# A change to a kernel

A Trainium2 kernel in Tile. Each change is traced through the code before it is run; then its result is given, and at the end why.

## The inputs

From the reference program:

~~~python
D_MODEL = 1024
BATCH = 1
SEQ = 2048
DEPTH = 1
N_META = 16
HEAD_DIM = 64
N_HEADS = D_MODEL // HEAD_DIM
N_KV_HEADS = N_HEADS // 4
GQA_GROUP = N_HEADS // N_KV_HEADS
WINDOW = 128
ATTN_BLOCK = 128
ROPE_THETA = 500000.0
ROPE_DIM = HEAD_DIM // 4
ML_HEADS = 4
ML_V_DIM = D_MODEL // ML_HEADS
ML_QK_DIM = ML_V_DIM // 2
ML_CHUNK = 64
CONV_WIDTH = 4
RMS_EPS = 1e-6
LN_EPS = 1e-6
NEG_BIG = -1e30
ATTN_WIDTH = N_HEADS * HEAD_DIM
KV_WIDTH = N_KV_HEADS * HEAD_DIM
ML_QK_WIDTH = ML_HEADS * ML_QK_DIM
ML_WIDTH = ML_HEADS * ML_V_DIM
SPLIT_SIZES = (ATTN_WIDTH, KV_WIDTH, KV_WIDTH, ATTN_WIDTH,
               2 * ML_QK_WIDTH, ML_WIDTH, ML_HEADS, ML_HEADS, ML_WIDTH, ML_WIDTH,
               D_MODEL, D_MODEL)
IN_WIDTH = sum(SPLIT_SIZES)
SPLIT_POINTS = tuple(int(c) for c in np.cumsum(SPLIT_SIZES)[:-1])
kernel_name = "hybrid_swa_sink_mlstm_gated_merge"
_drawn_inputs = setup_inputs
def setup_inputs(seed: int = 0) -> dict:
    key = jax.random.key(seed)
    ks = jax.random.split(key, 16)
    nrm = jax.random.normal
    x = nrm(ks[0], (BATCH, SEQ, D_MODEL), jnp.float32)
    meta_tokens = nrm(ks[1], (N_META, D_MODEL), jnp.float32)
    norm_pre = 1.0 + 0.01 * nrm(ks[2], (DEPTH, D_MODEL), jnp.float32)
    w_in = nrm(ks[3], (DEPTH, D_MODEL, IN_WIDTH), jnp.float32) * D_MODEL ** -0.5
    attn_sinks = 0.5 * nrm(ks[4], (DEPTH, N_HEADS), jnp.float32)
    conv_w = nrm(ks[5], (DEPTH, CONV_WIDTH, 2 * ML_QK_WIDTH), jnp.float32) * CONV_WIDTH ** -0.5
    conv_b = 0.01 * nrm(ks[6], (DEPTH, 2 * ML_QK_WIDTH), jnp.float32)
    i_bias = 0.1 * nrm(ks[7], (DEPTH, ML_HEADS), jnp.float32)
    f_bias = 3.0 + 3.0 * jax.random.uniform(ks[8], (DEPTH, ML_HEADS), jnp.float32)
    mlstm_gate_bias = jnp.concatenate([i_bias, f_bias], axis=-1)
    mlstm_head_norm = 1.0 + 0.01 * nrm(ks[9], (DEPTH, ML_WIDTH), jnp.float32)
    w_attn_out = nrm(ks[10], (DEPTH, ATTN_WIDTH, D_MODEL), jnp.float32) * ATTN_WIDTH ** -0.5
    w_mlstm_out = nrm(ks[11], (DEPTH, ML_WIDTH, D_MODEL), jnp.float32) * ML_WIDTH ** -0.5
    w_out = nrm(ks[12], (DEPTH, D_MODEL, D_MODEL), jnp.float32) * D_MODEL ** -0.5
    norm_post = 1.0 + 0.01 * nrm(ks[13], (DEPTH, D_MODEL), jnp.float32)
    return {"x": x, "meta_tokens": meta_tokens, "norm_pre": norm_pre, "w_in": w_in,
            "attn_sinks": attn_sinks, "conv_w": conv_w, "conv_b": conv_b,
            "mlstm_gate_bias": mlstm_gate_bias, "mlstm_head_norm": mlstm_head_norm,
            "w_attn_out": w_attn_out, "w_mlstm_out": w_mlstm_out, "w_out": w_out,
            "norm_post": norm_post}
def setup_inputs(seed=0):
    import zlib
    import numpy as np
    out = dict(_drawn_inputs(seed))
    spreads = {}
    factors = {'norm_pre': 3.849,
     'attn_sinks': 64.0,
     'conv_b': 64.0,
     'mlstm_head_norm': 51.111,
     'norm_post': 43.069}
    for name, (base, spread) in spreads.items():
        noise = np.random.default_rng([zlib.crc32(name.encode()), seed]).standard_normal(out[name].shape)
        drawn = base * np.exp(spread * noise) if base else spread * noise
        out[name] = __import__('jax').numpy.asarray(drawn.astype(out[name].dtype))
    for name, factor in factors.items():
        out[name] = (out[name] * factor).astype(out[name].dtype)
    return out
~~~

## The kernel

This version passes the check below. Parts that the changes do not touch are left out, as marked.

~~~python
from contextlib import ExitStack
import numpy as np
import concourse.bass as bass
import concourse.tile as tile
from concourse import mybir
from concourse._compat import with_exitstack
F32 = mybir.dt.float32
R = mybir.dt.float32r
BF = mybir.dt.bfloat16
I32 = mybir.dt.int32
AF = mybir.ActivationFunctionType
ALU = mybir.AluOpType
PSUM = bass.MemoryType.PSUM
DRAM = bass.MemoryType.DRAM
D = 1024
SEQ = 2048
NM = 16
KT = D // 128
NB = SEQ // 128
SB = 512
NH = 16
NG = 4
HD = 64
MH = 4
MV = 256
VW = MV + 2
EPS = 1e-6
HALF_BLOCKS = 8
# ... lines 29 to 32 left out
SBH = HALF_BLOCKS * 128 // SB
# ... lines 34 to 38 left out
SPLIT_LEAD = 2
C_Q, C_K, C_V, C_AZ, C_MQK, C_MV, C_I, C_F, C_O, C_MZ, C_GA, C_GM = (
# ... lines 41 to 43 left out
def _plan():
# ... lines 45 to 52 left out
    def fblock(tiles):
        plan.append(("F", tiles, sum((ft[t] for t in tiles), [])))
    def tg(g):
        cols = _r(C_Q + 256 * g, 256) + _r(C_K + 64 * g, 64) + _r(C_V + 64 * g, 64)
        if g == 0:
            cols += _r(C_I, 8)
        plan.append(("A", g, cols))
    def th(h):
# ... lines 61 to 77 stand in the diff
    tt, stt, ts = V.tensor_tensor, V.scalar_tensor_tensor, V.tensor_scalar
    def pool(name, bufs=1, space=None, es=ctx):
        kw = {} if space is None else {"space": space}
# ... lines 81 to 95 stand in the diff
    G.memset(mh_t, -0.5)
    ones_t = ctile("ones", [128, 128])
    V.memset(ones_t, 1.0)
    S.activation(ctile("act0", [128, 1]), ones_t[:, 0:1], AF.Square)
    def raw_loads(tiles, t0):
        for k in range(KT):
            nc.sync.dma_start(out=tiles[k], in_=xT[k, :, t0:t0 + SB])
    gpre_t = ctile("gpre", [128, KT])
    ident_t = ctile("ident", [128, 128])
    sink_t = ctile("sinks", [128, NH])
    negs_t = ctile("negs", [128, NH])
    cw_t = ctile("cw", [128, KT, 4])
    cb_t = ctile("cb", [128, KT])
    gb_t = ctile("gb", [128, 8])
    hn_t = ctile("hn", [128, KT])
# ... lines 111 to 114 left out
        for t, src in ((ident_t, ident), (rope_t, rope)):
            nc.sync.dma_start(out=t, in_=src)
    def late_consts():
        for t, src in ((sink_t, negs.partition_broadcast(128)), (bm_t, bmask), (sel_t, sel),
                       (gb_t, gbias.partition_broadcast(128)), (cw_t, cw), (cb_t, cb), (hn_t, hnorm)):
            nc.sync.dma_start(out=t, in_=src)
        ts(negs_t, sink_t, -1.0, None, ALU.mult)
    um_t = ctile("um", [128, 128])
    G.affine_select(um_t, ones_t, pattern=[[1, 128]], compare_op=ALU.is_gt, fill=0.0, base=0, channel_multiplier=-1)
    um_t = um_t.bitcast(I32)
    big_t = ctile("big", [128, 1])
    G.memset(big_t, BIG)
# ... lines 127 to 142 stand in the diff
            seq[0] += 1
# ... lines 144 to 152 stand in the diff
            his.append(hi)
            los.append(lo)
            if first:
                each(k, 1)
        return his, los
# ... lines 158 to 164 left out
    kcar = [ctile(f"kcar{g}", [128, 2, 128], R) for g in range(NG)]
    vcar = [ctile(f"vcar{g}", [128, 2, HD], R) for g in range(NG)]
    mcar = ctile("mcar", [1, MH])
    V.memset(mcar, 0.0)
# ... lines 169 to 175 stand in the diff
            kw = {} if bufs is None else {"bufs": bufs}
            return wk.tile(shape, dt, name=name, **kw)
        def meta_tokens():
            mss = wt("mss", [128, 2], bufs=1)
            for i in range(2):
                xs = stage.tile([128, SB], F32, name="xs")
# ... lines 182 to 190 left out
            mps = ps_p.tile([128, SB], F32, name="pj")
# ... lines 192 to 195 left out
        def meta_proj(wh, wl, c0, n, dst):
            ps = ps_a.tile([128, SB], F32, name="acc")
            i = 0
            for k in range(KT):
                for w in (wh[k], wl[k]):
                    T.matmul(ps[0:48, :n], lhsT=um[:, k, :], rhs=w[:, c0:c0 + n],
                             start=(i == 0), stop=(i == 2 * KT - 1))
                    i += 1
            tmp = stage.tile([128, SB], F32, name="xs")
            S.copy(tmp[:NM, :n], ps[32:32 + NM, :n])
            tt(dst, ps[0:NM, :n], tmp[:NM, :n], ALU.add)
        def apply_rope(view, pos, nh, p):
            c = rope_t[:p, pos:pos + 1, 0:16].broadcast_to([p, nh, 16])
            sn = rope_t[:p, pos:pos + 1, 16:24].broadcast_to([p, nh, 8])
            sp = rope_t[:p, pos:pos + 1, 24:32].broadcast_to([p, nh, 8])
            a = wt("ropa", [128, 6, 16], bufs=1)
            b = wt("ropb", [128, 6, 16], bufs=1)
            G.tensor_tensor(a[:p, :nh], view[:, :, 0:16], c, ALU.mult)
            G.tensor_tensor(b[:p, :nh, 0:8], view[:, :, 8:16], sn, ALU.mult)
            G.tensor_tensor(b[:p, :nh, 8:16], view[:, :, 0:8], sp, ALU.mult)
# ... lines 216 to 221 stand in the diff
        def slot():
            clock[0] += 1
            if queue and clock[0] >= clock[1] and clock[0] % SLOTS == CHAIN_PHASE:
                spawn(queue.pop(0))
                clock[1] = clock[0] + ATT_SLOTS
            for ch in list(active):
                if ch[0] <= clock[0]:
                    try:
                        ch[0] = clock[0] + next(ch[1])
                    except StopIteration:
                        active.remove(ch)
        def drain(all_=False):
            while queue or (all_ and active):
                slot()
        GTs = [None] * NHALF
        def gates(c, gt_raw, nb):
            n = nb * 4
            bi = gb_t[:, 0:4].rearrange("p (a h) -> p a h", a=1).broadcast_to([128, nb, 4])
            bf_ = gb_t[:, 4:8].rearrange("p (a h) -> p a h", a=1).broadcast_to([128, nb, 4])
            def gtile(nm):
# ... lines 242 to 248 stand in the diff
            tt(e, e, ff, ALU.min)
            S.activation(e, e, AF.Exp)
            ts(d, e, 2.0, None, ALU.add)
            V.reciprocal(d, d)
            tt(w, e, d, ALU.mult)
            tt(w2_, w, w, ALU.mult)
# ... lines 255 to 264 left out
            sc = stage.tile([128, SB], F32, name="xs")
            lr = sc[:n, 0:256]
            V.tensor_copy(lr, tr[:n, 0:256])
            X = stage.tile([128, SB], F32, name="xs").rearrange("p (a t) -> p a t", a=4)[:n]
# ... lines 269 to 274 left out
            t2 = ps_t.tile([128, SB], F32, name="tr")
# ... lines 276 to 286 left out
            t2 = ps_t.tile([128, SB], F32, name="tr")
# ... lines 288 to 300 left out
            t3 = ps_t.tile([128, SB], F32, name="tr")
# ... lines 302 to 314 left out
            kv = stage.tile([128, SB], F32, name="xs")[:NM, 0:200]
# ... lines 316 to 328 left out
        def attn_front(g, b, ps, rs=None):
            def put(dst, src):
                if rs is None:
                    S.copy(dst, src)
                else:
                    S.activation(dst, src, AF.Copy, scale=rs)
            qkv = wt("qkv", [128, 384], bufs=8)
            put(qkv[:, 0:320], ps[:, 0:320])
# ... lines 337 to 343 stand in the diff
            stt(vt[:, 1], ps[:, 320:384], 1.0 if rs is None else rs, f(vt)[:, 0], ALU.mult, ALU.subtract)
            return attn_block(g, b, qkv, vt, vp, last)
        def attn_block(g, b, qkv, vt, vp, last):
            tr = ps_t.tile([128, SB], F32, name="tr")
            for i in range(3):
                T.transpose(out=tr[:, 128 * i:128 * i + 128], in_=qkv[:, 128 * i:128 * i + 128], identity=ident_t)
# ... lines 350 to 359 left out
            if b > 0:
                src = f(kcar[g]) if b % HALF_BLOCKS == 0 else f(kring[0])[:, :, 144:272]
# ... lines 362 to 366 left out
            P = wt("P", [128, 4, 144], bufs=1)
            mn = wt("mn", [128, 16])
            c0 = 0 if b > 0 else 128
            for pr in range(2):
# ... lines 371 to 383 left out
                for pa in range(2):
                    S.activation(P[:, 2 * pa + pr], sp[:, pa, 128:272], AF.Exp, bias=mn[:, 2 * pr + pa:2 * pr + pa + 1],
                                 scale=-1.0, accum_out=mn[:, 4 + 2 * pr + pa:5 + 2 * pr + pa])
# ... lines 387 to 403 left out
            pc = wt("pc", [128, 2, 4, 128], R, bufs=1)
# ... lines 405 to 407 left out
            if b > 0:
                pp = wt("pp", [128, 2, 4, 128], R, bufs=1)
# ... lines 410 to 426 left out
            for i, (l, r) in enumerate(ops):
                T.matmul(acc, lhsT=l, rhs=r.rearrange("p s q -> p (s q)"), start=(i == 0), stop=(i == len(ops) - 1))
            bs = stage.tile([128, SB], F32, name="xs")[0:64]
            S.copy(bs, acc[64:128])
            ao = wt("ao", [128, 2, 128], bufs=1)
            aov = ao.rearrange("p a q -> p (a q)")
# ... lines 433 to 438 stand in the diff
            th = stage.tile([128, SB], F32, name="xs")
            S.activation(th[:, :n], acc[:, :n], AF.Tanh, scale=0.5)
            stt(dst, th[:, :n], 1.0, acc[:, :n], ALU.add, ALU.mult)
        def conv_sb(kind, h, ps, dst):
            tix = h if kind == "q" else 4 + h
            raw = wt("raw", [128, SB + 3], bufs=1)
            G.tensor_copy(raw[:, 0:3], halo[tix])
            S.copy(raw[:, 3:], ps)
            acc = stage.tile([128, SB], F32, name="xs")
            S.activation(acc, ps, AF.Identity, bias=cb_t[:, tix:tix + 1], scale=cw_t[:, tix, 3:4])
            G.tensor_copy(halo[tix], raw[:, SB:SB + 3])
            conv_silu(acc, raw, dst, tix, SB)
# ... lines 451 to 457 stand in the diff
            G.memset(raw, 0.0)
            for i in range(2):
                T.transpose(out=tr[:, 32 * i:32 * i + NM], in_=qk[:, 128 * i:128 * i + 128],
                            identity=ident_t[:NM, :NM])
                V.tensor_copy(raw[:, i, 3:], tr[:, 32 * i:32 * i + NM])
                V.tensor_copy(halo[4 * i + h], raw[:, i, NM:NM + 3])
            acc = wt("caccm", [128, NM], bufs=1)
            S.activation(acc, raw[:, 1, 3:], AF.Identity, bias=cb_t[:, 4 + h:5 + h], scale=cw_t[:, 4 + h, 3:4])
            km = wt("kTm", [128, NM], bufs=1)
            conv_silu(acc, raw[:, 1], km, 4 + h, NM)
            kmeta[0] = km
        def mlstm_meta(h, wh, wl, GT):
            v1 = stage.tile([128, SB], F32, name="xs")[:NM, 0:MV + 1]
# ... lines 471 to 475 left out
            kw = stage.tile([128, SB], F32, name="xs")[:NM, 0:128]
# ... lines 477 to 492 left out
        def mlstm_block(h, b, j, ps, qT, kT, GT, mrep):
            v1 = wt("v1", [128, 2, VW], R, bufs=3)
# ... lines 495 to 501 left out
        def mlstm_chain(h, b, j, v1, tho, qT, kT, GT, mrep):
# ... lines 503 to 519 left out
            dws = wt("dws", [128, 2, 2, 128], R)
# ... lines 521 to 543 left out
            th = ps_t.tile([128, SB], F32, name="tr")
# ... lines 545 to 549 left out
        def token_scales(c, s):
            ss = wt("ss", [128, 2, 4])
            r0 = c * HALF_BLOCKS * 128 + s * SB
            rs = wt("rs", [128, 2, 4], bufs=4)
            rsn[s] = rs
            for i in range(4):
                for j in range(2):
                    xs = stage.tile([128, SB], F32, name="xs")
# ... lines 558 to 562 left out
        def raw_first():
            tiles = [wt("P", [128, 4, 144], bufs=1).rearrange("p s q -> p (s q)")]
            tiles += [wt("pmb", [128, 4, 128], bufs=1).rearrange("p s q -> p (s q)")]
            tiles += [wt("v1", [128, 2, VW], bufs=3).rearrange("p a n -> p (a n)") for _ in range(3)]
            tiles += [wt("qs", [128, 2, 2, 128], bufs=1).rearrange("p a b q -> p (a b q)")]
            tiles += [wt("dws", [128, 2, 2, 128]).rearrange("p a b q -> p (a b q)") for _ in range(2)]
            return [t[:, 0:SB] for t in tiles]
        ssum = [None]
        def unscaled(s, k):
            src = raw_x[s][k]
            un = units.tile([128, 2, SB], R, name="un")
# ... lines 574 to 576 left out
                sq = stage.tile([128, SB], F32, name="xs")
# ... lines 578 to 586 left out
        def first_scales():
            ps = ps_a.tile([128, SB], F32, name="acc")
            for i in range(4):
                T.matmul(ps[:, i:i + 1], lhsT=ssum[0][:, 128 * i:128 * i + 128], rhs=ones_t[:, 0:1],
                         start=True, stop=True)
            rs = wt("rs", [128, 2, 4], bufs=4)
# ... lines 593 to 609 stand in the diff
                            in_=rs[:, 1, i:i + 1].broadcast_to([128, 128]), identity=ident_t)
            us = []
            yield us
            for k in range(KT):
                if k in (3, 6):
# ... lines 615 to 620 stand in the diff
                else:
                    S.copy(un[:, 0], xs)
                (G if k in pool else V).tensor_tensor(un[:, 1], xs, f(un)[:, 0], ALU.subtract)
                us.append(un)
        def token_proj(us, o, wh, wl, w, ps=None):
            if ps is None:
                ps = ps_p.tile([128, SB], F32, name="pj")
# ... lines 628 to 636 left out
        def feat_proj(us, i, wh, wl):
            ps = ps_p.tile([128, SB], F32, name="pj")
            n = 0
            for k in range(KT):
                for a, ww in ((0, wh), (1, wh), (0, wl)):
# ... lines 642 to 644 left out
                    if n % SLOT == 0 and n < 3 * KT:
                        slot()
            return ps
        def evict_f(nm, ix, ps, c, s, qT, kT):
            if nm in "qk":
                conv_sb(nm, ix, ps, (qT if nm == "q" else kT)[:, s * SB:(s + 1) * SB])
                return
# ... lines 652 to 665 stand in the diff
            banks += [two[:, 0], two[:, 1]]
            for m in range(4 * KT):
                k, i = divmod(m, 4)
                if m == 23:
                    first_scales()
                for n, (a, ww) in enumerate(((0, wh), (0, wl), (1, wh))):
# ... lines 672 to 674 left out
        for c in range(NHALF):
            b0 = c * HALF_BLOCKS
            nb = HALF_BLOCKS + (1 if c == 0 else 0)
            gt_raw = wt("gtr", [128, HALF_BLOCKS + 1, 8], bufs=1)
            if c == 0:
                G.memset(gt_raw[:, 0, 0:4], -BIG)
                G.memset(gt_raw[:, 0, 4:8], BIG)
# ... lines 682 to 689 stand in the diff
                        T.matmul(warm[:, 0:128], lhsT=ones_t, rhs=ones_t, start=True, stop=True)
                    raw_x = [raw_first(), None]
                    u[0] = [None] * KT
                    def each(k, ph):
                        if ph == 0:
                            nc.sync.dma_start(out=raw_x[0][k], in_=xT[k, :, 0:SB])
                            if k == 0:
# ... lines 697 to 713 stand in the diff
                                mt = meta_tokens()
                                next(mt)
                                u[1] = [unscaled(1, k) for k in range(KT)]
                                for _ in token_scales(0, 1):
# ... lines 718 to 726 left out
                            rs = rsn[i // 4][:, 1, i % 4:i % 4 + 1]
                        else:
                            ps = token_proj(u[i // 4], (i % 4) * 128, wh, wl, w)
                        with (tc.high_priority(offset=60) if rs is not None else ExitStack()):
                            chains.append(attn_front(arg, b0 + i, ps, rs))
                            if arg == 0 and rs is not None:
                                S.activation(gt_raw[:, i + nb - HALF_BLOCKS, :], ps[:, 384:392], AF.Copy, scale=rs)
                            elif arg == 0:
                                V.tensor_copy(gt_raw[:, i + nb - HALF_BLOCKS, :], ps[:, 384:392])
                        if c == 0 and i == 6:
                            start(attn_meta(arg, wh, wl, gt_raw))
# ... lines 738 to 748 stand in the diff
                                late = None
                        elif late is not None:
                            r_ = next(late, None)
                            if u[1] is None:
                                u[1] = r_
                                next(late)
                            if i == 3:
                                late = None
                    if c == 0:
                        clock[1] = max(clock[1], clock[0] + 4)
# ... lines 759 to 764 stand in the diff
                    for i in range(HALF_BLOCKS):
                        mrep = max_rows(c, i + nb - HALF_BLOCKS, arg)
                        ps = token_proj(u[i // 4], (i % 4) * 128, wh, wl, w)
                        if c == 0 and i == 0:
                            start(mlstm_meta(arg, wh, wl, GTs[c]))
                        if c > 0 and i == 0:
                            split_state(arg)
# ... lines 772 to 791 stand in the diff
                            t0 = (c + 1) * HALF_BLOCKS * 128
                            if n == 0:
# ... lines 794 to 892 stand in the diff
    a = {k: np.asarray(v) for k, v in inputs.items()}
    x = a["x"][0]
    w_in = a["w_in"][0]
    r = {}
    r["x"] = x
    r["xT"] = x.T.reshape(KT, 128, SEQ)
    r["mx"] = a["meta_tokens"]
# ... lines 900 to 907 stand in the diff
    r["gbias"] = a["mlstm_gate_bias"][0]
    r["hnorm"] = a["mlstm_head_norm"][0].reshape(KT, 128).T
    r["gpost"] = a["norm_post"][0]
    inv = np.float32(500000.0) ** (-np.arange(0, 16, 2, dtype=np.float32) / np.float32(16))
    ang = np.arange(NM + SEQ, dtype=np.float32)[:, None] * inv[None, :].astype(np.float32)
    cos, sin = np.cos(ang), np.sin(ang)
# ... lines 914 to 923 left out
def kernel(**inputs):
# ... lines 925 to 928 left out
    for name, a in _layout(inputs).items():
        arrays[f"in_{name}"] = a
        args.append(nc.dram_tensor(f"in_{name}", a.shape, mybir.dt.from_np(a.dtype), kind="ExternalInput").ap())
    args.append(nc.dram_tensor("out_0_dram", (SEQ, D), F32, kind="ExternalOutput").ap())
# ... lines 933 to 936 left out
~~~

## The check

Each version is built for the chip and then run in the instruction-level simulator with its race detector on. The run must end, and the outputs must be finite and agree with the reference within bounds. A version can fail by a data race, a semaphore race, a deadlock, NaN or inf, wrong values, a read of memory that it has not written, or a refusal by the build. The simulator fills memory that was never written with NaN and refuses most reads of bytes that still belong to an earlier tile. Tile gives a tile its slot at its first write; tiles of one tag take their slots in the order in which the code first writes them, while other ready work may be reordered; a deadlock over slots is found when the kernel is built.

## Change 1, to the kernel above

~~~diff
--- before.py
+++ after.py
@@ -61,17 +61,15 @@
         plan.append(("M", h, _r(C_MV + MV * h, MV) + _r(C_O + MV * h, MV)))
     for i in range(4):
         tg(i)
-        fblock([("ga", i), ("q", i), ("k", i), ("ga", i + 4)])
+        fblock([("q", i), ("k", i)])
         th(i)
-        if i < 3:
-            fblock([("az", 2 * i), ("az", 2 * i + 1), ("mz", 2 * i), ("mz", 2 * i + 1)])
-    fblock([("az", 6), ("az", 7), ("mz", 6), ("mz", 7)])
-    fblock([("gm", i) for i in range(4)])
-    fblock([("gm", i) for i in range(4, 8)])
+        if i % 2:
+            fblock([("ga", 2 * i - 2 + j) for j in range(4)])
     return plan
 PLAN = _plan()
+MATS = ("az", "mz", "gm", "att", "hm", "out")
 @with_exitstack
-def hybrid_layer(ctx: ExitStack, tc: tile.TileContext, x, xT, mx, mxT, gpre, w_all, w2, negs, cw, cb,
+def hybrid_layer(ctx: ExitStack, tc: tile.TileContext, x, xT, mx, mxT, gpre, w_all, wq, negs, cw, cb,
                  gbias, hnorm, gpost, rope, ident, sel, bmask, out):
     nc = tc.nc
     V, S, G, T = nc.vector, nc.scalar, nc.gpsimd, nc.tensor
@@ -81,15 +79,17 @@
         return es.enter_context(tc.tile_pool(name=name, bufs=bufs, **kw))
     const = pool("const")
     dram = pool("dram", 1, DRAM)
-    units = pool("units", 16)
-    wp = pool("wp", 9)
-    stage = pool("stage", 4)
-    ps_p = pool("ps_p", 2, PSUM)
-    ps_s = pool("ps_s", 1, PSUM)
-    ps_t = pool("ps_t", 2, PSUM)
-    ps_a = pool("ps_a", 2, PSUM)
+    es1 = ExitStack()
+    mconst = pool("mconst", 1, None, es1)
+    units = pool("units", 16, None, es1)
+    wp = pool("wp", 9, None, es1)
+    stage = pool("stage", 4, None, es1)
+    ps_p = pool("ps_p", 2, PSUM, es1)
+    ps_s = pool("ps_s", 1, PSUM, es1)
+    ps_t = pool("ps_t", 2, PSUM, es1)
+    ps_a = pool("ps_a", 2, PSUM, es1)
     def ctile(name, shape, dt=F32):
-        return const.tile(shape, dt, name=name)
+        return (const if name in ("mhalf", "hn") else mconst).tile(shape, dt, name=name)
     def f(t):
         return t.bitcast(F32)
     mh_t = ctile("mhalf", [128, HALF_BLOCKS + 1])
@@ -127,16 +127,60 @@
     mr_d = dram.tile([NHALF, 4 * (HALF_BLOCKS + 1), 128], F32, name="mr_d")
     att_d = dram.tile([KT, 128, SEQ], F32, name="att_d")
     hm_d = dram.tile([KT, 128, SEQ], F32, name="hm_d")
-    gate_d = {n: dram.tile([KT, 128, SEQ], F32, name=f"{n}_d") for n in ("az", "mz", "ga", "gm")}
+    part_d = dram.tile([KT, 128, SEQ], F32, name="part_d")
+    uo_d = [[dram.tile([128, 4, SB], F32, name=f"uo{c}{i}_d") for i in range(8)] for c in range(SEQ // (2 * SB))]
+    gate_d = {n: dram.tile([KT, 128, SEQ], F32, name=f"{n}_d") for n in ("ga", "gm")}
+    sw_d = [[dram.tile([128, 4 * SB], F32, name=f"sw{m}{i}_d") for i in range(4)] for m in range(len(MATS))]
+    op_d = {(n, c): [dram.tile([128, 4, SB], F32, name=f"op_{n}{c}{i}_d") for i in range(7)]
+            for n in ("att", "hm", "mg") for c in range(SEQ // (2 * SB))}
+    def token_sums(c):
+        b00, b10, t2, t1, t3, b11, t4, n01 = uo_d[c]
+        def add(dst, src):
+            G.dma_start(out=dst, in_=src, accum_op=ALU.add, max_dma_last_dim=4096)
+        add(t1, n01)
+        add(t3, n01)
+        add(t2, b00)
+        yield
+        add(t2, n01)
+        yield
+        add(t4, t2)
+        yield
+    def weight_sums():
+        for a in range(0, len(MATS), 2):
+            pair = (a, a + 1)
+            def cp(dst, src):
+                nc.sync.dma_start(out=dst, in_=src)
+            def add(dst, src):
+                G.dma_start(out=dst, in_=src, accum_op=ALU.add, max_dma_last_dim=4096)
+            for m in pair:
+                cp(sw_d[m][2], wq[m, 0, 0])
+                cp(sw_d[m][0], wq[m, 1, 1])
+            yield
+            for m in pair:
+                add(sw_d[m][2], wq[m, 0, 1])
+                add(sw_d[m][0], wq[m, 0, 1])
+            yield
+            for m in pair:
+                cp(sw_d[m][1], sw_d[m][2])
+            yield
+            for m in pair:
+                add(sw_d[m][1], wq[m, 1, 1])
+            yield
+            for m in pair:
+                cp(sw_d[m][3], sw_d[m][1])
+            yield
+            for m in pair:
+                add(sw_d[m][3], wq[m, 1, 0])
+            yield
     seq = [0]
     extra = [None]
-    def load_w(src, off, w, p2=None, each=None, lead=SPLIT_LEAD):
+    def load_w(src, off, w, each=None, lead=SPLIT_LEAD):
         his, los = [], []
         first = each is not None
         for k in range(KT):
             if first:
                 each(k, 0)
-            if p2 is None and seq[0] % 5 >= 3:
+            if seq[0] % 5 >= 3:
                 raw = extra[0].tile([128, SB], F32, name="wraw2")
             else:
                 raw = wp.tile([128, SB], F32, name="wraw", bufs=3)
@@ -144,9 +188,8 @@
             with (ExitStack() if first else tc.high_priority(offset=DMA_LEAD)):
                 nc.sync.dma_start(out=raw[:, :w],
                               in_=src[off + k * 128 * w:off + (k + 1) * 128 * w].rearrange("(p n) -> p n", n=w))
-            own = p2 is not None and k < 2
-            hi = p2.tile([128, SB], R, name="whi2", bufs=4) if own else wp.tile([128, SB], R, name="whi")
-            lo = p2.tile([128, SB], R, name="wlo2", bufs=4) if own else wp.tile([128, SB], R, name="wlo")
+            hi = wp.tile([128, SB], R, name="whi")
+            lo = wp.tile([128, SB], R, name="wlo")
             with (ExitStack() if first else tc.high_priority(offset=lead)):
                 S.copy(hi[:, :w], raw[:, :w])
                 tt(lo[:, :w], raw[:, :w], f(hi)[:, :w], ALU.subtract)
@@ -169,7 +212,7 @@
     um = ctile("umeta", [128, KT, 48], R)
     G.memset(f(um), 0.0)
     ctx.enter_context(tc.manual_schedule(engines={mybir.EngineType.PE}))
-    with ExitStack() as es1:
+    with es1:
         wk = pool("wk", 2, None, es1)
         extra[0] = wk
         def wt(name, shape, dt=F32, bufs=None):
@@ -216,6 +259,8 @@
             G.tensor_tensor(view[:, :, 0:16], a[:p, :nh], b[:p, :nh], ALU.add)
         active = []
         queue = []
+        done = [0]
+        total = 0
         clock = [0, 0]
         def spawn(gen, delay=0):
             active.append([clock[0] + delay, gen])
@@ -242,7 +287,8 @@
                 return wt(nm, [128, 36], bufs=1)[:, :n]
             def v3(t):
                 return t.rearrange("p (a h) -> p a h", h=4)
-            li, ff, e, d, w, w2_, p_ = (gtile(x) for x in ("g_li", "g_f", "g_e", "g_d", "g_w", "g_w2", "g_p"))
+            li, ff, e, d, w, p_ = (gtile(x) for x in ("g_li", "g_f", "g_e", "g_d", "g_w", "g_p"))
+            w2_ = e
             tt(v3(li), gt_raw[:, :nb, 0:4], bi, ALU.add)
             tt(v3(ff), gt_raw[:, :nb, 4:8], bf_, ALU.add)
             ts(e, ff, -1.0, None, ALU.mult)
@@ -337,7 +383,7 @@
             put(qkv[:, 320:384], ps[:, 256:320])
             apply_rope(qkv.rearrange("p (h d) -> p h d", d=64), b, 6, 128)
             last = b % HALF_BLOCKS == HALF_BLOCKS - 1
-            vt = vcar[g] if last and b < NB - 1 else wt("vt", [128, 2, HD], R, bufs=8)
+            vt = vcar[g] if last and b < NB - 1 else wt("vt", [128, 2, HD], R, bufs=10)
             vp = vcar[g] if b % HALF_BLOCKS == 0 else vring[0]
             vring[0] = vt
             put(vt[:, 0], ps[:, 320:384])
@@ -433,6 +479,7 @@
             tt(aov[0:64], acc[0:64, 0:256], bs[0:64, 0:256], ALU.add)
             tt(aov[64:128], acc[0:64, 256:512], bs[0:64, 256:512], ALU.add)
             nc.sync.dma_start(out=att_d[2 * g:2 * g + 2, :, b * 128:b * 128 + 128].rearrange("a p t -> p a t"), in_=ao)
+            done[0] += 1
         def conv_silu(acc, raw, dst, tix, n):
             for i in range(3):
                 stt(acc[:, :n], raw[:, i:i + n], cw_t[:, tix, i:i + 1], acc[:, :n], ALU.mult, ALU.add)
@@ -451,7 +498,7 @@
         kmeta = [None]
         def conv_meta(h, wh, wl):
             qk = stage.tile([128, SB], F32, name="xs")[:NM, 0:256]
-            meta_proj(wh, wl, 128, 256, qk)
+            meta_proj(wh, wl, 0, 256, qk)
             yield 4
             tr = ps_t.tile([128, SB], F32, name="tr")
             raw = wt("rawm", [128, 2, NM + 3], bufs=1)
@@ -593,17 +640,21 @@
             ts(rs[:, 0], ps[:, 0:4], 1.0 / D, EPS, ALU.mult, ALU.add)
             G.tensor_tensor(rs[:, 1], rs[:, 0], mh_t[:, 0:4], ALU.pow)
             rsn[0] = rs
-        def raw_tiles(t0):
+        def raw_tiles(t0, first=False):
             tiles = []
             for n in ("qT", "kT"):
                 t = wt(n, [128, HALF_BLOCKS * 128], bufs=1)
                 tiles += [t[:, 0:SB], t[:, SB:2 * SB]]
-            for n in ("pc", "pp"):
-                t = wt(n, [128, 2, 4, 128], bufs=1).rearrange("p a s q -> p a (s q)")
-                tiles += [t[:, 0], t[:, 1]]
+            if first:
+                for n in ("pc", "pp"):
+                    t = wt(n, [128, 2, 4, 128], bufs=1).rearrange("p a s q -> p a (s q)")
+                    tiles += [t[:, 0], t[:, 1]]
+            else:
+                tiles += [wt("v1", [128, 2, VW], bufs=3).rearrange("p a n -> p (a n)")[:, 0:SB] for _ in range(3)]
+                tiles += [wt("dws", [128, 2, 2, 128]).rearrange("p a b q -> p (a b q)")]
             raw_loads(tiles, t0)
             return tiles
-        def tokens(raw, rs, pool=(), dve=()):
+        def tokens(raw, rs, t0, pool=(), dve=()):
             pr = ps_a.tile([128, SB], F32, name="acc")
             for i in range(4):
                 T.transpose(out=pr[:, 128 * i:128 * i + 128],
@@ -615,6 +666,13 @@
                     yield
                 xs = raw[k]
                 stt(xs, xs, gpre_t[:, k:k + 1], pr, ALU.mult, ALU.mult)
+                c_, s_ = divmod(t0 // SB, 2)
+                for i in ((0, 3), (5, 4, 2))[s_] if s_ == k // 4 else (() if s_ else (1,)):
+                    nc.sync.dma_start(out=uo_d[c_][i][:, k % 4], in_=xs)
+                if s_ != k // 4:
+                    neg = stage.tile([128, SB], F32, name="xs")
+                    S.activation(neg, xs, AF.Copy, scale=-1.0)
+                    nc.sync.dma_start(out=uo_d[c_][7 if s_ else 6][:, k % 4], in_=neg)
                 un = units.tile([128, 2, SB], R, name="un")
                 if k in dve:
                     V.tensor_copy(un[:, 0], xs)
@@ -652,14 +710,13 @@
             t0 = c * HALF_BLOCKS * 128 + s * SB
             th = stage.tile([128, SB], F32, name="xs")
             S.activation(th, ps, AF.Tanh, scale=0.5)
-            if nm in ("az", "mz"):
-                stt(th, th, 1.0, ps, ALU.add, ALU.mult)
             nc.sync.dma_start(out=gate_d[nm][ix, :, t0:t0 + SB], in_=th)
         def start(gen):
             spawn(gen, next(gen))
         rsn = [None] * SBH
         u = [None, None]
         late = None
+        sums = weight_sums()
         def first_proj(us, wh, wl, w):
             banks = [ps_p.tile([128, SB], F32, name="pj") for _ in range(2)]
             two = ps_s.tile([128, 2, SB], F32, name="s")
@@ -682,8 +739,12 @@
             off = 0
             for pi, (kind, arg, cols) in enumerate(PLAN):
                 w = len(cols)
-                if kind == "A":
-                    drain()
+                if c or pi > 1:
+                    next(sums, None)
+                if pi in (4, 6, 8):
+                    if pi == 4:
+                        usums = token_sums(c)
+                    next(usums)
                 if c == 0 and pi == 0:
                     warm = ps_a.tile([128, SB], F32, name="acc")
                     for _ in range(9):
@@ -697,17 +758,19 @@
                                 nc.sync.dma_start(out=gpre_t, in_=gpre)
                         else:
                             u[0][k] = unscaled(0, k)
-                    wh, wl = load_w(w_all, off, w, None, each)
+                    wh, wl = load_w(w_all, off, w, each)
                 else:
                     wh, wl = load_w(w_all, off, w, lead=100 if c == 0 and pi == 1 else SPLIT_LEAD)
                 off += D * w
                 if c == 0 and pi == 0:
-                    raw_x[1] = raw_tiles(SB)
+                    raw_x[1] = raw_tiles(SB, True)
                     early_consts()
                 if kind == "A":
                     chains = []
                     for i in range(HALF_BLOCKS):
                         rs = None
+                        while len(queue) > HALF_BLOCKS - 1 - i or done[0] < total - HALF_BLOCKS + i:
+                            slot()
                         if c == 0 and arg == 0:
                             if i == 0:
                                 first_ps = first_proj(u[0], wh, wl, w)
@@ -738,11 +801,11 @@
                         slot()
                         if c == 0 and arg == 0 and i >= 3:
                             if i == 3:
-                                scaled = tokens(raw_x[0], rsn[0], dve=(0, 2, 4, 6))
+                                scaled = tokens(raw_x[0], rsn[0], 0, dve=(0, 2, 4, 6))
                                 u[0] = next(scaled)
                             next(scaled, None)
                             if i == 7:
-                                late = tokens(raw_x[1], rsn[1], pool=(1, 3, 5, 7))
+                                late = tokens(raw_x[1], rsn[1], SB, pool=(1, 3, 5, 7))
                                 u[1] = next(late)
                                 for _ in late:
                                     pass
@@ -759,6 +822,7 @@
                     if arg == 0:
                         spawn(gates(c, gt_raw, nb))
                     queue.extend(chains)
+                    total += len(chains)
                     if c + 1 < NHALF and arg in (1, 2):
                         spawn(token_scales(c + 1, arg - 1))
                 elif kind == "M":
@@ -772,20 +836,21 @@
                         spawn(mlstm_block(arg, b0 + i, i + nb - HALF_BLOCKS, ps, qT, kT, GTs[c], mrep))
                         slot()
                 else:
-                    if arg[1][0] == "q":
+                    hasq = arg[0][0] == "q"
+                    if hasq:
                         qT = wt("qT", [128, HALF_BLOCKS * 128], bufs=1)
                         kT = wt("kT", [128, HALF_BLOCKS * 128], bufs=1)
                     lastp = pi == len(PLAN) - 1
                     if not lastp and (c > 0 or pi > 1):
-                        order = [(i, s) for i in range(4) for s in range(SBH)]
+                        order = [(i, s) for i in range(len(arg)) for s in range(SBH)]
                     else:
-                        order = [(i, s) for s in range(SBH) for i in range(4)]
+                        order = [(i, s) for s in range(SBH) for i in range(len(arg))]
                     un = []
                     for n, (i, s) in enumerate(order):
                         nm, ix = arg[i]
                         ps = feat_proj(u[s], i, wh, wl)
-                        if c == 0 and n == 0 and arg[1][0] == "q":
-                            start(conv_meta(arg[1][1], wh, wl))
+                        if c == 0 and n == 0 and hasq:
+                            start(conv_meta(arg[0][1], wh, wl))
                         evict_f(nm, ix, ps, c, s, qT, kT)
                         slot()
                         if lastp and c + 1 < NHALF:
@@ -794,99 +859,216 @@
                                 raw = raw_tiles(t0)
                             elif i == 3:
                                 if s + 1 < SBH:
-                                    un = [list(tokens(raw, rsn[s]))[0], None]
+                                    un = [list(tokens(raw, rsn[s], t0))[0], None]
                                     raw = raw_tiles(t0 + SB)
                     if un:
                         u = un
-                        late = tokens(raw, rsn[1])
+                        late = tokens(raw, rsn[1], (c + 1) * HALF_BLOCKS * 128 + SB)
         drain(True)
-    p2 = pool("p2", 2)
-    gpost_t = p2.tile([128, D], F32, name="gpost", bufs=1)
-    nc.sync.dma_start(out=gpost_t, in_=gpost.partition_broadcast(128))
-    def split_unit(src):
-        un = units.tile([128, 2, SB], R, name="un")
-        S.copy(un[:, 0], src)
-        tt(un[:, 1], src, f(un)[:, 0], ALU.subtract)
-        return un
-    for s in range(SEQ // SB):
-        sl = slice(s * SB, (s + 1) * SB)
-        part = [None] * KT
-        mg = [None] * KT
-        for ph, (src, zn, gn) in enumerate(((att_d, "az", "ga"), (hm_d, "mz", "gm"))):
-            us = []
-            with (tc.high_priority(offset=150) if s == 0 and ph == 0 else ExitStack()):
-                for k in range(KT):
-                    early = s == 0 and ph == 0
-                    if early:
-                        a = p2.tile([128, SB], F32, name=f"part{k}", bufs=1)
-                    else:
-                        a = stage.tile([128, SB], F32, name="xs")
-                    nc.sync.dma_start(out=a, in_=src[k, :, sl])
-                    if early:
-                        if k % 2 == 0:
-                            zz = p2.tile([128, D], F32, name="y", bufs=4)
-                        z = zz[:, k % 2 * SB:(k % 2 + 1) * SB]
-                    else:
-                        z = p2.tile([128, SB], F32, name="zl", bufs=3)
-                    nc.sync.dma_start(out=z, in_=gate_d[zn][k, :, sl])
-                    if ph == 0:
-                        tt(a, a, z, ALU.mult)
-                    else:
-                        stt(a, a, hn_t[:, k:k + 1], z, ALU.mult, ALU.mult)
-                    us.append(split_unit(a))
-            for nb_ in range(2):
-                wh, wl = load_w(w2, (2 * ph + nb_) * D * SB, SB, p2)
-                for i in range(4):
-                    j = nb_ * 4 + i
-                    th = p2.tile([128, SB], F32, name="tl", bufs=3)
-                    nc.sync.dma_start(out=th, in_=gate_d[gn][j, :, sl])
-                    ps = ps_p.tile([128, SB], F32, name="pj")
-                    n = 0
-                    for k in range(KT):
-                        for a, ww in ((0, wh), (1, wh), (0, wl)):
-                            T.matmul(ps, lhsT=ww[k][:, 128 * i:128 * i + 128], rhs=us[k][:, a],
-                                     start=(n == 0), stop=(n == 3 * KT - 1))
-                            n += 1
-                    if ph == 0:
-                        part[j] = p2.tile([128, SB], F32, name=f"part{j}", bufs=1)
-                        stt(part[j], th, 1.0, ps, ALU.add, ALU.mult)
-                    else:
-                        stt(th, th, 1.0, ps, ALU.add, ALU.mult)
-                        tt(part[j], part[j], th, ALU.add)
-                        mg[j] = split_unit(part[j])
-        w_o = load_w(w2, 4 * D * SB, SB, p2)
-        ys, sss = [], []
-        for i in range(4):
-            ys.append(p2.tile([128, D], F32, name="y", bufs=4))
-            sss.append(p2.tile([128, 4], F32, name="yss", bufs=4))
-        for nb_ in range(2):
-            wh, wl = w_o if nb_ == 0 else load_w(w2, 5 * D * SB, SB, p2)
-            for i in range(4):
-                ps = ps_p.tile([128, SB], F32, name="pj")
-                n = 0
-                for k in range(KT):
-                    for a, ww in ((0, wh), (0, wl), (1, wh)):
-                        T.matmul(ps, lhsT=mg[k][:, a, 128 * i:128 * i + 128], rhs=ww[k],
-                                 start=(n == 0), stop=(n == 3 * KT - 1))
-                        n += 1
-                y, ss = ys[i], sss[i]
-                jk = p2.tile([128, SB], BF, name="jk2", bufs=1)
-                S.activation(jk, ps, AF.Square, accum_out=ss[:, nb_:nb_ + 1])
-                cs = slice(nb_ * SB, (nb_ + 1) * SB)
-                if nb_ == 0:
-                    tt(y[:, cs], ps, gpost_t[:, cs], ALU.mult)
-                    ts(ss[:, 2:3], ss[:, 0:1], 1.0 / D, 16.0 * EPS, ALU.mult, ALU.add)
-                    continue
-                r0 = s * SB + i * 128
-                xr = p2.tile([128, D], F32, name="xr")
-                nc.sync.dma_start(out=xr, in_=x[r0:r0 + 128, :])
-                ts(ss[:, 2:3], ss[:, 1:2], 1.0 / D, ss[:, 2:3], ALU.mult, ALU.add)
-                G.tensor_tensor(ss[:, 3:4], ss[:, 2:3], mh_t[:, 0:1], ALU.pow)
-                tt(y[:, cs], ps, gpost_t[:, cs], ALU.mult)
+    PRODS = (("P1", 0, "w00", "b00"), ("P2", 1, "w10", "b10"), ("P6", 0, "s2", "t2"), ("P5", 1, "s1", "t1"),
+             ("P7", 0, "s3", "t3"), ("P3", 1, "s4", "b11"), ("P4", 0, "w11", "t4"))
+    NP = len(PRODS)
+    NPAIR = SEQ // (2 * SB)
+    post = pool("post", 1)
+    res = pool("res", 1)
+    ring = pool("ring", 1)
+    ps_1 = pool("ps_1", 4, PSUM)
+    ps_0 = pool("ps_0", 4, PSUM)
+    SETS = [(n, c, ("u", c)) for c in range(NPAIR) for n in ("az", "mz", "gm")]
+    SETS += [(n, c, ("w", n)) for n in ("att", "hm", "out") for c in range(NPAIR)]
+    OPD = {"att": "att", "hm": "hm", "out": "mg"}
+    IDX = {"P1": 0, "P2": 1, "P6": 2, "P5": 3, "P7": 4, "P3": 5, "P4": 6}
+    def split(pl, nm, src, p, sign=1.0, bufs=None):
+        raw = src.pop(0)
+        op = pl.tile([128, 2, 2, SB], R, name=nm, **({} if bufs is None else {"bufs": bufs}))
+        if sign == 1.0:
+            S.copy(op[:, 0], raw)
+            tt(op[:, 1], raw, f(op)[:, 0], ALU.subtract)
+        else:
+            S.activation(op[:, 0], raw, AF.Copy, scale=sign)
+            stt(op[:, 1], raw, sign, f(op)[:, 0], ALU.mult, ALU.subtract)
+        return op
+    def weight_src(n, name):
+        m = MATS.index(n)
+        v = sw_d[m][int(name[1]) - 1] if name[0] == "s" else wq[m, int(name[1]), int(name[2])]
+        return v.rearrange("p (k n) -> p k n", k=4)
+    N = len(SETS) * NP
+    fetched, ready, resident = {}, {}, {}
+    def fetch(n):
+        u, i = divmod(n, NP)
+        nm, c, key = SETS[u]
+        w_src = weight_src(nm, PRODS[i][2])
+        b_src = (uo_d[c] if key[0] == "u" else op_d[OPD[nm], c])[i]
+        srcs = [w_src, b_src] if key[0] == "u" else [b_src, w_src]
+        if u and SETS[u - 1][2] == key:
+            srcs.pop()
+        fetched[n] = []
+        for src in srcs:
+            for p in range(2):
+                raw = ring.tile([128, 2, SB], F32, name="raw", bufs=4)
+                nc.sync.dma_start(out=raw, in_=src[:, 2 * p:2 * p + 2])
+                fetched[n].append(raw)
+    def prep(n):
+        u, i = divmod(n, NP)
+        raws = fetched.pop(n)
+        st = [split(ring, "st", raws, p, bufs=4) for p in range(2)]
+        if raws:
+            sign = -1.0 if SETS[u][2][0] == "u" and PRODS[i][0] == "P6" else 1.0
+            resident[i] = [split(res, f"r{i}{p}", raws, p, sign) for p in range(2)]
+        ready[n] = (st, resident[i])
+    banks = [[None] * 4, [None] * 4]
+    e1, e2, e5 = [None] * 4, [None] * 4, [None] * 4
+    keep, ysum, gpost_t = {}, {}, []
+    def etile():
+        return post.tile([128, SB], F32, name="e", bufs=8)
+    def ld(src):
+        t = post.tile([128, SB], F32, name="ld", bufs=3)
+        nc.sync.dma_start(out=t, in_=src)
+        return t
+    def kept(nh, sh, g):
+        if nh == sh:
+            t = post.tile([128, SB], F32, name="b22" if nh else "b11", bufs=4)
+            keep[nh, g] = t
+        else:
+            t = post.tile([128, SB], F32, name="bt", bufs=2)
+        return t
+    def store(dst, t):
+        nc.sync.dma_start(out=dst, in_=t)
+    def operands(on, c, nh, sh, g, b):
+        d = op_d[on, c]
+        if (nh, sh) == (0, 0):
+            store(d[IDX["P1"]][:, g], b)
+        elif (nh, sh) == (1, 1):
+            store(d[IDX["P3"]][:, g], b)
+        elif (nh, sh) == (0, 1):
+            b11, b22 = keep[0, g], keep[1, g]
+            tt(b11, b11, b, ALU.subtract)
+            store(d[IDX["P5"]][:, g], b11)
+            tt(b, b22, b, ALU.subtract)
+            store(d[IDX["P7"]][:, g], b)
+            stt(b22, b11, -1.0, b22, ALU.mult, ALU.subtract)
+            store(d[IDX["P6"]][:, g], b22)
+        else:
+            store(d[IDX["P2"]][:, g], b)
+            t2 = keep[1, g]
+            stt(t2, t2, -1.0, b, ALU.mult, ALU.subtract)
+            store(d[IDX["P4"]][:, g], t2)
+    def finish_rows(c, sh, i, y):
+        ss = ysum.pop((sh, i))
+        r0 = (2 * c + sh) * SB + i * 128
+        ts(ss[:, 2:3], ss[:, 0:1], 1.0 / D, 16.0 * EPS, ALU.mult, ALU.add)
+        ts(ss[:, 2:3], ss[:, 1:2], 1.0 / D, ss[:, 2:3], ALU.mult, ALU.add)
+        G.tensor_tensor(ss[:, 3:4], ss[:, 2:3], mh_t[:, 0:1], ALU.pow)
+        for nh in range(2):
+            cs = slice(nh * SB, (nh + 1) * SB)
+            xr = ld(x[r0:r0 + 128, cs])
+            stt(y[nh], y[nh], ss[:, 3:4], xr, ALU.mult, ALU.add)
+            store(out[r0:r0 + 128, cs], y[nh])
+    def quarter(nm, c, nh, sh, g, bank, e):
+        j = 4 * nh + g
+        t0 = (2 * c + sh) * SB
+        sl = slice(t0, t0 + SB)
+        if nm == "out":
+            y = kept(nh, sh, g)
+            if (sh, g) not in ysum:
+                ysum[sh, g] = post.tile([128, 4], F32, name="yss", bufs=8)
+            ss = ysum[sh, g]
+            if not gpost_t:
                 for j in range(2):
-                    cs = slice(j * SB, (j + 1) * SB)
-                    stt(y[:, cs], y[:, cs], ss[:, 3:4], xr[:, cs], ALU.mult, ALU.add)
-                    nc.sync.dma_start(out=out[r0:r0 + 128, cs], in_=y[:, cs])
+                    t = post.tile([128, SB], F32, name="th", bufs=2)
+                    nc.sync.dma_start(out=t, in_=gpost[j * SB:(j + 1) * SB].partition_broadcast(128))
+                    gpost_t.append(t)
+                S.activation(gpost_t[1], gpost_t[1], AF.Copy, scale=-1.0)
+            if e is None:
+                S.activation(etile(), bank, AF.Square, accum_out=ss[:, nh:nh + 1])
+                tt(y, bank, gpost_t[nh], ALU.mult)
+            else:
+                tt(y, bank, e, ALU.add)
+                S.activation(e, y, AF.Square, accum_out=ss[:, nh:nh + 1])
+                tt(y, y, gpost_t[nh], ALU.mult)
+            if nh != sh:
+                finish_rows(c, sh, g, [y, keep[1, g]] if nh == 0 else [keep[0, g], y])
+            return
+        if e is not None:
+            tt(e, bank, e, ALU.add)
+        v = bank if e is None else e
+        if nm == "gm":
+            th = post.tile([128, SB], F32, name="th", bufs=2)
+            S.activation(th, v, AF.Tanh, scale=-0.5 if nh else 0.5)
+            store(gate_d["gm"][j, :, sl], th)
+        elif nm in ("az", "mz"):
+            a = ld((att_d if nm == "az" else hm_d)[j, :, sl])
+            th = post.tile([128, SB], F32, name="th", bufs=2)
+            S.activation(th, v, AF.Tanh, scale=0.5)
+            stt(th, th, -1.0 if nh else 1.0, v, ALU.add, ALU.mult)
+            b = kept(nh, sh, g)
+            if nm == "az":
+                tt(b, a, th, ALU.mult)
+            else:
+                stt(b, a, hn_t[:, j:j + 1], th, ALU.mult, ALU.mult)
+            operands("att" if nm == "az" else "hm", c, nh, sh, g, b)
+        elif nm == "att":
+            th = ld(gate_d["ga"][j, :, sl])
+            b = post.tile([128, SB], F32, name="bt", bufs=2)
+            stt(b, th, 1.0, v, ALU.add, ALU.mult)
+            store(part_d[j, :, sl], b)
+        else:
+            th, pt = ld(gate_d["gm"][j, :, sl]), ld(part_d[j, :, sl])
+            b = kept(nh, sh, g)
+            stt(th, th, 1.0, v, ALU.add, ALU.mult)
+            if nh:
+                stt(b, pt, -1.0, th, ALU.mult, ALU.subtract)
+            else:
+                tt(b, pt, th, ALU.add)
+            operands("mg", c, nh, sh, g, b)
+    with tc.high_priority(offset=300):
+        for n in range(2):
+            fetch(n)
+        prep(0)
+    for n in range(N):
+        u, i = divmod(n, NP)
+        nm, c, key = SETS[u]
+        name, bset = PRODS[i][0], (PRODS[i][1] + u) % 2
+        if n + 2 < N:
+            fetch(n + 2)
+        if n + 1 < N:
+            with (tc.high_priority(offset=200) if n == 0 else ExitStack()):
+                prep(n + 1)
+        fresh = name in ("P1", "P2", "P5")
+        if name in ("P1", "P2"):
+            banks[bset] = [(ps_1 if bset else ps_0).tile([128, SB], F32, name="x") for _ in range(4)]
+        st, rs_ = ready.pop(n)
+        ow, ob = (st, rs_) if key[0] == "u" else (rs_, st)
+        order_ = [(p, g, kk) for p in range(2) for g in range(4) for kk in range(2)]
+        if n == N - 1:
+            order_ = [(p, g, kk) for g in range(4) for p in range(2) for kk in range(2)]
+        for p, g, kk in order_:
+            for m, (a, b) in enumerate(((0, 0), (0, 1), (1, 0))):
+                if nm == "out":
+                    l, r = ob[p][:, a, kk, 128 * g:128 * g + 128], ow[p][:, b, kk]
+                else:
+                    l, r = ow[p][:, a, kk, 128 * g:128 * g + 128], ob[p][:, b, kk]
+                T.matmul(banks[bset][g], lhsT=l, rhs=r, start=(fresh and p == 0 and kk == 0 and m == 0),
+                         stop=(p == 1 and kk == 1 and m == 2), skip_group_check=True)
+        for g in range(4):
+            bk = banks[bset][g]
+            if name == "P1":
+                e1[g] = etile()
+                S.copy(e1[g], bk)
+            elif name == "P2":
+                quarter(nm, c, 0, 0, g, bk, e1[g])
+            elif name == "P6":
+                e2[g] = etile()
+                S.copy(e2[g], bk)
+            elif name == "P5":
+                e5[g] = etile()
+                S.copy(e5[g], bk)
+            elif name == "P7":
+                quarter(nm, c, 1, 1, g, bk, e5[g])
+            elif name == "P3":
+                quarter(nm, c, 0, 1, g, bk, e2[g])
+            else:
+                quarter(nm, c, 1, 0, g, bk, None)
 def _pack(w, cols):
     return np.ascontiguousarray(w[:, cols]).reshape(-1)
 def _layout(inputs):
@@ -900,8 +1082,8 @@
     r["mxT"] = a["meta_tokens"].T.reshape(KT, 128, NM).transpose(1, 0, 2)
     r["gpre"] = a["norm_pre"][0].reshape(KT, 128).T
     r["w_all"] = np.concatenate([_pack(w_in, cols) for _, _, cols in PLAN])
-    r["w2"] = np.concatenate([_pack(a[n][0], slice(i * SB, (i + 1) * SB))
-                              for n in ("w_attn_out", "w_mlstm_out", "w_out") for i in range(2)])
+    mats = [w_in[:, c:c + D] for c in (C_AZ, C_MZ, C_GM)] + [a[n][0] for n in ("w_attn_out", "w_mlstm_out", "w_out")]
+    r["wq"] = np.stack([m.reshape(2, 4, 128, 2, SB).transpose(0, 3, 2, 1, 4).reshape(2, 2, 128, 4 * SB) for m in mats])
     r["negs"] = a["attn_sinks"][0]
     r["cw"] = a["conv_w"][0].T.reshape(KT, 128, 4).transpose(1, 0, 2)
     r["cb"] = a["conv_b"][0].reshape(KT, 128).T
~~~

### Trace

1. Hunks in order.
- Plan: F blocks become ("q",i),("k",i); ga blocks come after M1 and M3; az, mz and gm leave phase one. `wq` replaces `w2`.
- Pools: `es1` now owns mconst, units, wp, stage and four PSUM pools; const keeps mhalf and hn.
- DRAM tiles `part_d`, `uo_d`, `sw_d`, `op_d`; generators `token_sums`, `weight_sums`.
- `load_w` loses `p2`.
- `done`/`total`; `w2_ = e`; vt bufs 8 to 10; `conv_meta` offset 0.
- `raw_tiles` uses v1 and dws instead of pc and pp after the first call; `tokens` stores units to `uo_d`.
- `drain()` becomes a rolling wait.
- Phase two is rewritten as seven products per set in pools post, res, ring, ps_1, ps_0.
- The host packs `wq`.

2. Plan indices. The list is A0 F0 M0 A1 F1 M1 Fga A2 F2 M2 A3 F3 M3 Fga, so pi runs 0..13 and lastp is pi 13, a four-entry block; `elif i == 3` still fires there. ga indices `2 * i - 2 + j` give 0..3 and 4..7. `meta_proj(wh, wl, 0, 256, qk)` matches q then k at columns 0..255.

3. Generators. `next(sums, None)` runs 12 times for c=0 and 14 for c=1; 18 are needed (three pairs, six steps). `usums` gets three nexts at pi 4, 6, 8 and holds three yields, the final add standing before the third. Are the units written by then? For c=1 the late tokens finish by block 3 of pi 0. For c=0 both finish in A0. The adds depend on those stores through DRAM tiles, which Tile tracks.

4. Rolling wait. Can `while len(queue) > HALF_BLOCKS - 1 - i or done[0] < total - HALF_BLOCKS + i` spin for ever? At A0 total=0, so both parts are false. At A1, i=0, total=8: one old chain must be spawned. At i=7 the queue must be empty and done at least 7 of 8. Each `slot()` advances the clock and steps active chains, and `done[0] += 1` ends each attention chain; it terminates. Slots: before new vt i, old chains 0..i-1 are finished; live old vt run from i-1, at most 9-i, plus i+1 new is 10, equal to `bufs=10`. For qkv, i+1 old chains have been spawned, and a spawned chain takes its first step in the same `slot()`, emitting its transposes. Later readers of qkv in lines 350 to 359 are not printed.

5. `raw_tiles` at pi 13. The old use came after other F blocks; now it follows M3. v1 gives three slots, dws one, qT and kT four pieces: eight tiles. Could a dws of an unfinished chain follow the raw dws and wait on PE work behind it? dws has two slots. With raw in one, a first later dws takes the other; a second would need either slot freed, and the raw tile's waits on `stt(xs, xs, ..., pr, ...)`, whose transposes come later on PE. That needs two or more chains to be before their dws after a whole `feat_proj` and its slots. Chain lengths and SLOT are left out, so this is open but not shown. Waiting on qT itself only holds back a DMA until those chains finish.

6. `w2_ = e`: `tt(w, e, d, ...)` precedes `tt(w2_, w, w, ...)`. Any later read of e lies in unprinted lines 255 to 264.

7. `tokens`. Operands by (s_, k half): (0,0) stores B00 to b00 and t1; (1,1) stores B11 to b11, t3, t2; (0,1) stores b10 and -B10 in t4; (1,0) stores -B01 in n01. Sums: t1=B00-B01, t3=B11-B01, t2=B11+B00-B01, t4=t2-B10. All eight tiles have a writer. The accumulating adds run on G, which is the SWDGE queue; the Trainium skill's DMA page ties accumulation to that. Two adds into t2 must not overlap; they touch one DRAM tile, so Tile orders the second behind the first.

8. Weight sums: s1=w11+w01, s3=w00+w01, s2=s3+w11, s4=s2+w10. With output half nh=1 negated these are -S1, S3, -S2, S4 of the Winograd scheme. P5=s1*t1=S1T1; P6 uses sign -1 on t2, S2T2; P4 adds w11*t4, the wanted subtraction. Outputs: P1+P2; (P1+P6+P7)+P5 at (1,1); (P5+P3)+e2 at (0,1); P1+P6+P7+P4 at (1,0). The nh=1 negation is undone: `scale=-0.5 if nh`, `-1.0 if nh` in the az stt, the hm `stt(b, pt, -1.0, th, ...)`, and negated gpost_t[1].

9. `operands` for w keys: b11 becomes B00-B01 (P5), b becomes B11-B01 (P7), b22 becomes -t2 (P6, hence sign 1), then t2tile*-1-B10 = t4. The quarter order P2, P7, P3, P4 makes keep[0] and keep[1] before use.

10. PSUM. ps_1 and ps_0 hold 4+4 banks. P1 starts fresh, P6, P7, P4 accumulate in the same tile; P2 and P5 start fresh, P3 adds. Does `stop` lose the sum? The Trainium skill's PSUM page says last_mm has no observable effect and bits stay until the next first_mm there; each bank has one unfinished matmul group at a time, so none clears another's unfinished sum. Copies e1, e2, e5 are ordered against later matmuls by Tile.

11. Space in phase two, bytes per partition: e 16384, ld 6144, b11 8192, b22 8192, bt 4096, th 4096, yss about 256: 47360. res 14*8192=114688. ring 16384+32768=49152. Sum 211200 plus two tiny constants, near 211300, against about 208 KiB. It fits by about 1.5 KiB.

12. Slots in phase two. Around a key change fetch(n+2) and fetch(n+1) ask for up to eight raw with four slots; the later DMA waits for `prep(n+1)`, whose own loads are earlier, so no cycle. st has 4 slots, two per product, and prep(n+1) waits only on matmuls n-1. e holds e1 and e2, then e5 takes e1's slots after P2. th: gpost_t keeps both slots, but only az, mz and gm use th earlier and none follows. r tiles: a new key's prep follows the matmul of the old.

13. Reads across sets: op_d for att and hm is complete before att c=0 starts; out c=1 operands come from hm c=1, finished before out c=0 begins. hn_t and mh_t live in const. DVE operands take at most one PSUM input in every quarter.

14. Forecast: no fault follows from the printed lines. Riskiest is the accumulation across the seven products and the DRAM sums, closed by `fresh = name in ("P1", "P2", "P5")` and the sign algebra. The remaining risk is a slot deadlock around dws at pi 13 and the tight SBUF total. A pass is expected.

Verdict before the run: it passes the check (chance of passing: 75 in 100).

### Result

The version read memory that it had not written, or went out of bounds.

~~~text
RuntimeError: Attempt to read data for sbuf tensor halo0_205 (id: 34) accessed memory that's uninitialized
~~~

## Trying a fix

The message says that a read of the SBUF tensor `halo0_205` found bytes never written. `conv_sb` begins with `G.tensor_copy(raw[:, 0:3], halo[tix])`; for q of head 0, `tix` is 0. Only `conv_meta` seeds that tile, after its `yield 4`, so four slots after `start`. The old block began with `("ga", i)`, whose eviction and further slots came before q. The change to `fblock([("q", i), ("k", i)])` makes `evict_f` run `conv_sb` directly after `start(conv_meta(...))`, with no slot between. The seed must be emitted before the first q eviction; waiting there keeps the new plan. The same slip threatens M0: F0 shrank from eight projections to four, while `gates` runs in slots and nothing makes `max_rows` wait for it, so a wait is added there too.

~~~diff
--- before.py
+++ after.py
@@ -822,4 +822,5 @@
                     if arg == 0:
                         spawn(gates(c, gt_raw, nb))
+                        gate_ch = active[-1]
                     queue.extend(chains)
                     total += len(chains)
@@ -827,4 +828,6 @@
                         spawn(token_scales(c + 1, arg - 1))
                 elif kind == "M":
+                    while gate_ch in active:
+                        slot()
                     for i in range(HALF_BLOCKS):
                         mrep = max_rows(c, i + nb - HALF_BLOCKS, arg)
@@ -852,4 +855,7 @@
                         if c == 0 and n == 0 and hasq:
                             start(conv_meta(arg[0][1], wh, wl))
+                            meta_ch = active[-1]
+                            while meta_ch in active:
+                                slot()
                         evict_f(nm, ix, ps, c, s, qT, kT)
                         slot()
~~~

`conv_meta` has one yield before its halo writes, so four slots finish it and every q and k eviction then follows its seed. The second wait does nothing where `gates` has already ended. Both only advance chains, with one `pj` tile open at the first wait, and add no tile. The message stopped the run early, so a later fault may be hidden: a left-out read of `e` in `gates`, or the sums and signs of phase two. A slot deadlock from the shifted interleaving is less likely. Chance of passing: 70 in 100.

The patched version passed the check.

The run confirms that the waits clear the read of `halo0_205` and that the whole version passes; it was not run on a chip. The wait on `meta_ch` cures the fault; it runs the four slots of the delay at once, so no projection or eviction of F0 lies between the two parts of `conv_meta` any more. The `gates` wait was not tested alone, and its need is a guess at the left-out body of `max_rows`. The waits do not "only advance chains": `slot()` also starts queued ones.

## Why change 1 failed

Tile orders conflicting accesses in the order in which the code emits them, so it cannot place a write before a read of the same bytes emitted earlier. `spawn(gen, next(gen))` emits only up to the yield. Before the change the rest of the first trip after `start`, with its slot, and the slots inside q's `feat_proj` lay between; how many those are depends on `SLOT`, which is left out. A chip would be harmed: stale history, and the late meta write would overwrite the tail that `conv_sb` saved.

The trace in hindsight. Step 2 was the place. It tested the moved start only for columns, "`meta_proj(wh, wl, 0, 256, qk)` matches q then k", and passed over what `yield 4` does to the rest of the generator. That the halo writes still came before the first q eviction was assumed without a check.

No step wrote out the n=0 trip of F0: `feat_proj`, `start(...)`, `evict_f`, `slot()`. The resume time is clock + 4, and nothing advances the clock before `conv_sb` reads `halo[tix]`. That holds whatever `SLOT` is, so step 14's claim that no fault follows from the printed lines was false.

The deadlock around dws and the SBUF total, named in step 14 as remaining risks, did not stop the patched version either.

To carry over. When a change reorders or removes work items between a generator's delayed start and the first consumer of what it writes, count the `slot()` calls between them against the yielded delay. Do this for the first trip, because Tile orders conflicting accesses by emission and cannot supply a write that the code has not yet emitted.
